# Query-projection weight preparation moved ahead of the end of the last differential head pair, on ScalarE, VectorE and TensorE

A Trainium2 kernel in raw Bass, reviewed for correctness before it was run.

## The reference

~~~python
import math
import jax, jax.numpy as jnp
from jax import lax
import numpy as np
D_MODEL = 2048
BATCH = 1
SEQ = 256
DEPTH = 1
MIX_WIDTH = D_MODEL
DIFF_WIDTH = MIX_WIDTH // 2
MLA_WIDTH = MIX_WIDTH - DIFF_WIDTH
DH_DIFF = 64
DV_DIFF = 2 * DH_DIFF
H_DIFF = DIFF_WIDTH // DV_DIFF
QK_NOPE = 128
QK_ROPE = 64
QK_HEAD = QK_NOPE + QK_ROPE
V_MLA = 128
H_MLA = MLA_WIDTH // V_MLA
Q_LORA = 512
KV_LORA = 256
ROPE_THETA = 10000.0
D_FF = ((8 * D_MODEL + 3 * 256 - 1) // (3 * 256)) * 256
REL_BUCKETS = 32
REL_MAX_DIST = 128
Q_BLOCK = 128
EPS = 1e-6
Q_DIFF_COLS = H_DIFF * 2 * DH_DIFF
K_DIFF_COLS = H_DIFF * 2 * DH_DIFF
V_DIFF_COLS = H_DIFF * DV_DIFF
IN_COLS = Q_DIFF_COLS + K_DIFF_COLS + V_DIFF_COLS + Q_LORA + KV_LORA + QK_ROPE
def rms_norm(x, g):
    xf = x.astype(jnp.float32)
    y = xf * lax.rsqrt(jnp.mean(xf * xf, axis=-1, keepdims=True) + EPS)
    return (y * g.astype(jnp.float32)).astype(x.dtype)
def t5_bucket(rel):
    nb = REL_BUCKETS // 2
    max_exact = nb // 2
    base = jnp.where(rel > 0, nb, 0)
    n = jnp.abs(rel)
    nf = jnp.maximum(n, 1).astype(jnp.float32)
    large = max_exact + (jnp.log(nf / max_exact) / math.log(REL_MAX_DIST / max_exact)
                         * (nb - max_exact)).astype(jnp.int32)
    large = jnp.minimum(large, nb - 1)
    return base + jnp.where(n < max_exact, n, large)
def rope_tables(seq):
    pos = jnp.arange(seq, dtype=jnp.float32)
    inv = 1.0 / (ROPE_THETA ** (jnp.arange(0, QK_ROPE, 2, dtype=jnp.float32) / QK_ROPE))
    ang = pos[:, None] * inv[None, :]
    return jnp.cos(ang)[:, None, :], jnp.sin(ang)[:, None, :]
def rope_tail(x, cos, sin):
    nope, pe = x[..., :QK_NOPE], x[..., QK_NOPE:]
    half = QK_ROPE // 2
    x1, x2 = pe[..., :half], pe[..., half:]
    c, s = cos.astype(x.dtype), sin.astype(x.dtype)
    return jnp.concatenate([nope, x1 * c - x2 * s, x2 * c + x1 * s], axis=-1)
def to_blocks(t):
    b, s = t.shape[:2]
    return jnp.moveaxis(t.reshape(b, s // Q_BLOCK, Q_BLOCK, *t.shape[2:]), 1, 0)
def from_blocks(t):
    t = jnp.moveaxis(t, 0, 1)
    return t.reshape(t.shape[0], t.shape[1] * t.shape[2], *t.shape[3:])
def differential_attention(q, k, v, lam, rel_bias):
    s = q.shape[1]
    scale = DH_DIFF ** -0.5
    k_pos = jnp.arange(s, dtype=jnp.int32)
    lam32 = lam.astype(jnp.float32)
    def block(args):
        q_blk, i = args
        logits = jnp.einsum('bqhcd,bkhcd->bchqk', q_blk, k).astype(jnp.float32) * scale
        q_pos = i * Q_BLOCK + jnp.arange(Q_BLOCK, dtype=jnp.int32)
        bias = rel_bias[t5_bucket(k_pos[None, :] - q_pos[:, None])]
        logits = logits + jnp.transpose(bias, (2, 0, 1)).astype(jnp.float32)
        p = jax.nn.softmax(logits, axis=-1)
        a = (p[:, 0] - lam32 * p[:, 1]).astype(v.dtype)
        return jnp.einsum('bhqk,bkhe->bqhe', a, v)
    out = lax.map(block, (to_blocks(q), jnp.arange(s // Q_BLOCK, dtype=jnp.int32)))
    return from_blocks(out)
def latent_attention(q, k, v):
    scale = QK_HEAD ** -0.5
    def block(q_blk):
        logits = jnp.einsum('bqhd,bkhd->bhqk', q_blk, k).astype(jnp.float32) * scale
        p = jax.nn.softmax(logits, axis=-1).astype(v.dtype)
        return jnp.einsum('bhqk,bkhd->bqhd', p, v)
    return from_blocks(lax.map(block, to_blocks(q)))
def first_inputs(seed: int = 0) -> dict:
    key = jax.random.key(seed)
    ks = jax.random.split(key, 24)
    f32 = jnp.float32
    L = DEPTH
    def w(k, shape, fan_in, scale=1.0):
        return jax.random.normal(k, shape, f32) * (scale * fan_in ** -0.5)
    def gain(k, shape):
        return 1.0 + 0.02 * jax.random.normal(k, shape, f32)
    return {
        "x": jax.random.normal(ks[0], (BATCH, SEQ, D_MODEL), f32),
        "c": jax.random.normal(ks[1], (BATCH, D_MODEL), f32),
        "rel_bias": 0.5 * jax.random.normal(ks[2], (REL_BUCKETS, H_DIFF), f32),
        "w_ada": w(ks[3], (L, D_MODEL, 6 * D_MODEL), D_MODEL, 0.5),
        "b_ada": 0.1 * jax.random.normal(ks[4], (L, 6 * D_MODEL), f32),
        "g_norm1": gain(ks[5], (L, D_MODEL)),
        "w_in": w(ks[6], (L, D_MODEL, IN_COLS), D_MODEL),
        "g_q_diff": gain(ks[7], (L, DH_DIFF)),
        "g_k_diff": gain(ks[8], (L, DH_DIFF)),
        "lambda_vecs": 0.1 * jax.random.normal(ks[9], (L, 4, DH_DIFF), f32),
        "g_subln": gain(ks[10], (L, DV_DIFF)),
        "g_q_a": gain(ks[11], (L, Q_LORA)),
        "w_q_b": w(ks[12], (L, Q_LORA, H_MLA * QK_HEAD), Q_LORA),
        "g_kv_a": gain(ks[13], (L, KV_LORA)),
        "w_kv_b": w(ks[14], (L, KV_LORA, H_MLA * (QK_NOPE + V_MLA)), KV_LORA),
        "g_q_mla": gain(ks[15], (L, QK_HEAD)),
        "g_k_mla": gain(ks[16], (L, QK_HEAD)),
        "w_out": w(ks[17], (L, MIX_WIDTH, D_MODEL), MIX_WIDTH),
        "g_norm2": gain(ks[18], (L, D_MODEL)),
        "w_gate": w(ks[19], (L, D_MODEL, D_FF), D_MODEL),
        "w_up": w(ks[20], (L, D_MODEL, D_FF), D_MODEL),
        "w_down": w(ks[21], (L, D_FF, D_MODEL), D_FF),
    }
def first_block(x, c, rel_bias, w_ada, b_ada, g_norm1, w_in, g_q_diff, g_k_diff, lambda_vecs,
              g_subln, g_q_a, w_q_b, g_kv_a, w_kv_b, g_q_mla, g_k_mla, w_out,
              g_norm2, w_gate, w_up, w_down):
    b, s, _ = x.shape
    cos, sin = rope_tables(s)
    c_act = jax.nn.silu(c)
    for l in range(DEPTH):
        lambda_init = 0.8 - 0.6 * math.exp(-0.3 * l)
        mod = c_act @ w_ada[l] + b_ada[l]
        sh1, sc1, gt1, sh2, sc2, gt2 = [m[:, None, :] for m in jnp.split(mod, 6, axis=-1)]
        h = rms_norm(x, g_norm1[l]) * (1 + sc1) + sh1
        proj = h @ w_in[l]
        o = 0
        q_d = proj[..., o:o + Q_DIFF_COLS].reshape(b, s, H_DIFF, 2, DH_DIFF); o += Q_DIFF_COLS
        k_d = proj[..., o:o + K_DIFF_COLS].reshape(b, s, H_DIFF, 2, DH_DIFF); o += K_DIFF_COLS
        v_d = proj[..., o:o + V_DIFF_COLS].reshape(b, s, H_DIFF, DV_DIFF); o += V_DIFF_COLS
        cq = proj[..., o:o + Q_LORA]; o += Q_LORA
        ckv = proj[..., o:o + KV_LORA]; o += KV_LORA
        k_pe = proj[..., o:o + QK_ROPE]
        lv = lambda_vecs[l]
        lam = (jnp.exp(jnp.sum(lv[0] * lv[1])) - jnp.exp(jnp.sum(lv[2] * lv[3]))
               + lambda_init)
        q_d = rms_norm(q_d, g_q_diff[l])
        k_d = rms_norm(k_d, g_k_diff[l])
        a_out = differential_attention(q_d, k_d, v_d, lam, rel_bias)
        a_out = (rms_norm(a_out, g_subln[l]) * (1.0 - lambda_init)).reshape(b, s, DIFF_WIDTH)
        q_m = (rms_norm(cq, g_q_a[l]) @ w_q_b[l]).reshape(b, s, H_MLA, QK_HEAD)
        kv = (rms_norm(ckv, g_kv_a[l]) @ w_kv_b[l]).reshape(b, s, H_MLA, QK_NOPE + V_MLA)
        k_nope, v_m = kv[..., :QK_NOPE], kv[..., QK_NOPE:]
        k_m = jnp.concatenate(
            [k_nope, jnp.broadcast_to(k_pe[:, :, None, :], (b, s, H_MLA, QK_ROPE))], axis=-1)
        q_m = rope_tail(rms_norm(q_m, g_q_mla[l]), cos, sin)
        k_m = rope_tail(rms_norm(k_m, g_k_mla[l]), cos, sin)
        b_out = latent_attention(q_m, k_m, v_m).reshape(b, s, MLA_WIDTH)
        mix = jnp.concatenate([a_out, b_out], axis=-1) @ w_out[l]
        x = x + gt1 * mix
        h2 = rms_norm(x, g_norm2[l]) * (1 + sc2) + sh2
        ffn = (jax.nn.silu(h2 @ w_gate[l]) * (h2 @ w_up[l])) @ w_down[l]
        x = x + gt2 * ffn
    return x
N_MEM = 256
BRANCH_W = 1024
N_BRANCH = 3
CHUNK = 128
SG_GROUPS = 8
SG_GROUP_W = BRANCH_W // SG_GROUPS
SSM_GROUP_W = 16
SSM_GROUPS = BRANCH_W // SSM_GROUP_W
SSM_STATE = 64
XA_HEADS = 4
XA_HEAD_DIM = BRANCH_W // XA_HEADS
N_IN = 7 * BRANCH_W + N_BRANCH * D_MODEL
DT_MIN = 1e-3
DT_MAX = 1e-1
EIG_CLIP = 1e-4
def rms_norm_2(x, g):
    xf = x.astype(jnp.float32)
    y = xf * lax.rsqrt(jnp.mean(xf * xf, axis=-1, keepdims=True) + EPS)
    return (y * g.astype(jnp.float32)).astype(x.dtype)
def layer_norm(x, g, b):
    xf = x.astype(jnp.float32)
    mu = jnp.mean(xf, axis=-1, keepdims=True)
    xc = xf - mu
    y = xc * lax.rsqrt(jnp.mean(xc * xc, axis=-1, keepdims=True) + EPS)
    return (y * g.astype(jnp.float32) + b.astype(jnp.float32)).astype(x.dtype)
def spatial_gating(u, v, ln_g, ln_b, w_s, b_s):
    bsz, seq, _ = v.shape
    n_chunks = seq // CHUNK
    vn = layer_norm(v, ln_g, ln_b).reshape(bsz, n_chunks, CHUNK, SG_GROUPS, SG_GROUP_W)
    causal = jnp.tril(jnp.ones((CHUNK, CHUNK), dtype=bool))
    w = jnp.where(causal[None], w_s, 0).astype(vn.dtype)
    z = jnp.einsum('gts,bcsgd->bctgd', w, vn) + b_s.T[None, None, :, :, None].astype(vn.dtype)
    return u * z.reshape(bsz, seq, BRANCH_W)
def s5_branch(u, a_re, a_im, log_dt, b_re, b_im, c_re, c_im, d, glu_w, glu_b):
    bsz, seq, _ = u.shape
    f32 = jnp.float32
    uf = u.astype(f32).reshape(bsz, seq, SSM_GROUPS, SSM_GROUP_W)
    lam = lax.complex(jnp.minimum(a_re.astype(f32), -EIG_CLIP), a_im.astype(f32))
    dt = jnp.exp(log_dt.astype(f32))[:, None]
    lam_bar = jnp.exp(lam * dt)
    b_mat = lax.complex(b_re.astype(f32), b_im.astype(f32))
    b_bar = ((lam_bar - 1) / lam)[:, :, None] * b_mat
    c_mat = lax.complex(c_re.astype(f32), c_im.astype(f32))
    bu = jnp.einsum('bsgh,gph->bsgp', uf.astype(jnp.complex64), b_bar)
    a_el = jnp.broadcast_to(lam_bar, bu.shape)
    def combine(left, right):
        a_l, s_l = left
        a_r, s_r = right
        return a_r * a_l, a_r * s_l + s_r
    _, states = lax.associative_scan(combine, (a_el, bu), axis=1)
    y = jnp.einsum('bsgp,ghp->bsgh', states, c_mat).real + d.astype(f32) * uf
    y = jax.nn.gelu(y.reshape(bsz, seq, BRANCH_W)).astype(u.dtype)
    return y * jax.nn.sigmoid(y @ glu_w + glu_b)
def memory_cross_attention(q, mem_n, w_k, w_v):
    bsz, seq, _ = q.shape
    n_mem = mem_n.shape[1]
    qh = q.reshape(bsz, seq, XA_HEADS, XA_HEAD_DIM)
    k = (mem_n @ w_k).reshape(bsz, n_mem, XA_HEADS, XA_HEAD_DIM)
    v = (mem_n @ w_v).reshape(bsz, n_mem, XA_HEADS, XA_HEAD_DIM)
    scores = jnp.einsum('bshd,bmhd->bhsm', qh, k).astype(jnp.float32) * (XA_HEAD_DIM ** -0.5)
    p = jax.nn.softmax(scores, axis=-1).astype(v.dtype)
    o = jnp.einsum('bhsm,bmhd->bshd', p, v)
    return o.reshape(bsz, seq, BRANCH_W)
def hybrid_layer(x, mem, pre_g, post_g, mem_g, w_in, sg_ln_g, sg_ln_b, sg_w, sg_b,
                 a_re, a_im, log_dt, b_re, b_im, c_re, c_im, d, glu_w, glu_b,
                 xa_wk, xa_wv, w_branch, w_out):
    bsz, seq, _ = x.shape
    h = rms_norm_2(x, pre_g)
    proj = h @ w_in
    splits = [BRANCH_W * i for i in range(1, 8)]
    a_u, a_v, a_g, b_x, b_g, x_q, x_g, gate_logits = jnp.split(proj, splits, axis=-1)
    y_a = spatial_gating(a_u, a_v, sg_ln_g, sg_ln_b, sg_w, sg_b) * jax.nn.silu(a_g)
    y_b = s5_branch(b_x, a_re, a_im, log_dt, b_re, b_im, c_re, c_im, d, glu_w, glu_b) * jax.nn.silu(b_g)
    y_x = memory_cross_attention(x_q, rms_norm_2(mem, mem_g), xa_wk, xa_wv) * jax.nn.silu(x_g)
    ys = jnp.stack([y_a, y_b, y_x], axis=2)
    branch = jnp.einsum('bsnc,ncd->bsnd', ys, w_branch)
    gates = jax.nn.sigmoid(gate_logits.reshape(bsz, seq, N_BRANCH, D_MODEL))
    merged = jnp.sum(gates * branch, axis=2)
    out = merged @ w_out
    return x + rms_norm_2(out, post_g)
def second_inputs(seed: int = 0) -> dict:
    key = jax.random.key(seed)
    ks = jax.random.split(key, 26)
    f32 = jnp.float32
    def nrm(k, shape, scale):
        return jax.random.normal(k, shape, f32) * scale
    L, D, W = DEPTH, D_MODEL, BRANCH_W
    G, H, P = SSM_GROUPS, SSM_GROUP_W, SSM_STATE
    x = nrm(ks[0], (BATCH, SEQ, D), 1.0)
    mem = nrm(ks[1], (BATCH, N_MEM, D), 1.0)
    pre_norm_g = 1.0 + nrm(ks[2], (L, D), 0.05)
    post_norm_g = 1.0 + nrm(ks[3], (L, D), 0.05)
    mem_norm_g = 1.0 + nrm(ks[4], (L, D), 0.05)
    w_in = nrm(ks[5], (L, D, N_IN), D ** -0.5)
    sg_ln_g = 1.0 + nrm(ks[6], (L, W), 0.05)
    sg_ln_b = nrm(ks[7], (L, W), 0.01)
    sg_w = nrm(ks[8], (L, SG_GROUPS, CHUNK, CHUNK), 0.5 * CHUNK ** -0.5)
    sg_b = 1.0 + nrm(ks[9], (L, SG_GROUPS, CHUNK), 0.1)
    ssm_a_re = -0.5 + nrm(ks[10], (L, G, P), 0.01)
    ssm_a_im = jnp.broadcast_to(math.pi * jnp.arange(P, dtype=f32), (L, G, P))
    ssm_log_dt = jax.random.uniform(ks[11], (L, G), f32, math.log(DT_MIN), math.log(DT_MAX))
    ssm_b_re = nrm(ks[12], (L, G, P, H), (2 * H) ** -0.5)
    ssm_b_im = nrm(ks[13], (L, G, P, H), (2 * H) ** -0.5)
    ssm_c_re = nrm(ks[14], (L, G, H, P), P ** -0.5)
    ssm_c_im = nrm(ks[15], (L, G, H, P), P ** -0.5)
    ssm_d = nrm(ks[16], (L, G, H), 0.5)
    glu_w = nrm(ks[17], (L, W, W), W ** -0.5)
    glu_b = nrm(ks[18], (L, W), 0.01)
    xa_wk = nrm(ks[19], (L, D, W), D ** -0.5)
    xa_wv = nrm(ks[20], (L, D, W), D ** -0.5)
    w_branch = nrm(ks[21], (L, N_BRANCH, W, D), W ** -0.5)
    w_out = nrm(ks[22], (L, D, D), D ** -0.5)
    return {'x': x, 'mem': mem, 'pre_norm_g': pre_norm_g, 'post_norm_g': post_norm_g,
            'mem_norm_g': mem_norm_g, 'w_in': w_in, 'sg_ln_g': sg_ln_g, 'sg_ln_b': sg_ln_b,
            'sg_w': sg_w, 'sg_b': sg_b, 'ssm_a_re': ssm_a_re, 'ssm_a_im': ssm_a_im,
            'ssm_log_dt': ssm_log_dt, 'ssm_b_re': ssm_b_re, 'ssm_b_im': ssm_b_im,
            'ssm_c_re': ssm_c_re, 'ssm_c_im': ssm_c_im, 'ssm_d': ssm_d, 'glu_w': glu_w,
            'glu_b': glu_b, 'xa_wk': xa_wk, 'xa_wv': xa_wv, 'w_branch': w_branch, 'w_out': w_out}
def second_block(x, mem, pre_norm_g, post_norm_g, mem_norm_g, w_in, sg_ln_g, sg_ln_b, sg_w, sg_b,
              ssm_a_re, ssm_a_im, ssm_log_dt, ssm_b_re, ssm_b_im, ssm_c_re, ssm_c_im, ssm_d,
              glu_w, glu_b, xa_wk, xa_wv, w_branch, w_out):
    for l in range(DEPTH):
        x = hybrid_layer(x, mem, pre_norm_g[l], post_norm_g[l], mem_norm_g[l], w_in[l],
                         sg_ln_g[l], sg_ln_b[l], sg_w[l], sg_b[l],
                         ssm_a_re[l], ssm_a_im[l], ssm_log_dt[l], ssm_b_re[l], ssm_b_im[l],
                         ssm_c_re[l], ssm_c_im[l], ssm_d[l], glu_w[l], glu_b[l],
                         xa_wk[l], xa_wv[l], w_branch[l], w_out[l])
    return x
def setup_inputs(seed=0):
    out = dict(first_inputs(seed))
    for name, value in second_inputs(seed + 1).items():
        if name != "x":
            out[name + "_2"] = value
    return out
def reference(
    x, c, rel_bias, w_ada, b_ada, g_norm1, w_in, g_q_diff, g_k_diff, lambda_vecs, g_subln,
    g_q_a, w_q_b, g_kv_a, w_kv_b, g_q_mla, g_k_mla, w_out, g_norm2, w_gate, w_up, w_down, mem_2,
    pre_norm_g_2, post_norm_g_2, mem_norm_g_2, w_in_2, sg_ln_g_2, sg_ln_b_2, sg_w_2, sg_b_2,
    ssm_a_re_2, ssm_a_im_2, ssm_log_dt_2, ssm_b_re_2, ssm_b_im_2, ssm_c_re_2, ssm_c_im_2,
    ssm_d_2, glu_w_2, glu_b_2, xa_wk_2, xa_wv_2, w_branch_2, w_out_2,
):
    x = first_block(
        x, c, rel_bias, w_ada, b_ada, g_norm1, w_in, g_q_diff, g_k_diff, lambda_vecs, g_subln,
        g_q_a, w_q_b, g_kv_a, w_kv_b, g_q_mla, g_k_mla, w_out, g_norm2, w_gate, w_up, w_down,
    )
    return second_block(
        x, mem_2, pre_norm_g_2, post_norm_g_2, mem_norm_g_2, w_in_2, sg_ln_g_2, sg_ln_b_2,
        sg_w_2, sg_b_2, ssm_a_re_2, ssm_a_im_2, ssm_log_dt_2, ssm_b_re_2, ssm_b_im_2,
        ssm_c_re_2, ssm_c_im_2, ssm_d_2, glu_w_2, glu_b_2, xa_wk_2, xa_wv_2, w_branch_2,
        w_out_2,
    )
_drawn_inputs = setup_inputs
def setup_inputs(seed=0):
    import zlib
    import numpy as np
    out = dict(_drawn_inputs(seed))
    spreads = {}
    factors = {'g_norm1': 8.0,
     'g_q_diff': 8.0,
     'g_k_diff': 8.0,
     'lambda_vecs': 8.0,
     'g_subln': 23.774,
     'g_q_a': 8.0,
     'g_kv_a': 8.0,
     'g_q_mla': 8.0,
     'g_k_mla': 8.0,
     'g_norm2': 7.068,
     'mem_norm_g_2': 41.711,
     'sg_ln_g_2': 42.456,
     'sg_ln_b_2': 64.0,
     'ssm_a_re_2': 64.0,
     'ssm_a_im_2': 26.352,
     'ssm_log_dt_2': 27.616,
     'ssm_b_re_2': 35.032,
     'ssm_b_im_2': 37.008,
     'ssm_c_re_2': 36.416,
     'ssm_c_im_2': 37.72,
     'glu_w_2': 27.0,
     'glu_b_2': 64.0,
     'pre_norm_g_2': 4.963,
     'post_norm_g_2': 8.0,
     'sg_w_2': 2.723,
     'sg_b_2': 8.0,
     'ssm_d_2': 8.0}
    for name, (base, spread) in spreads.items():
        noise = np.random.default_rng([zlib.crc32(name.encode()), seed]).standard_normal(out[name].shape)
        drawn = base * np.exp(spread * noise) if base else spread * noise
        out[name] = __import__('jax').numpy.asarray(drawn.astype(out[name].dtype))
    for name, factor in factors.items():
        out[name] = (out[name] * factor).astype(out[name].dtype)
    return out
~~~

## The kernel before

This version passed the check below.

Parts that the change does not touch are left out, as marked.

~~~python
from contextlib import ExitStack, contextmanager
import numpy as np
import concourse.bass as bass
from concourse import mybir
F32 = mybir.dt.float32
F32R = mybir.dt.float32r
ALU = mybir.AluOpType
ACT = mybir.ActivationFunctionType
AXX = mybir.AxisListType.X
P = 128
SEQ = 256
TT = SEQ // P
D = 2048
KD = D // P
W = 512
EPS = 1e-6
HD = 8
FF = 5632
IN1 = 3904
BW = 1024
IN2 = 7 * BW + 3 * D
SLOTS = 4
RING = 4
AW = 2 * W
LAMBDA_INIT = 0.2
SC_DIFF = 64 ** -0.5
SC_MLA = 192 ** -0.5
SC_X = 256 ** -0.5
TWO_PI = (6.28125, 1.9350051879882812e-03, 3.0199159819568e-07)
ROUND = 12582912.0
ROWS = {}
# ... lines 32 to 37 left out
NROWS = _at
WIDE_ROWS = {"c": "c", "g_norm1": "g_norm1", "g_norm2": "g_norm2", "mem_g": "mem_norm_g_2", "pre_g": "pre_norm_g_2"}
ROW_DMAS = len(ROWS) - len(WIDE_ROWS) + 2
SMALL_DMAS = 8
# ... lines 42 to 46 left out
C_Q = ("gaga", "gaga", "gg")
IN_ORDER = (6, 7, 0, 1, 2, 3, 4, 5)
# ... lines 49 to 52 left out
D_SEGS = ("gggggggg", "gbgbgbgbgbgbgbgb", "ggggbbgbgbbgbg", "gbgbgbgbgbgbgg")
RING_AGAIN = {8: 4, 9: 20}
BY_RING = 7
QUARTERS = 4
TAU = 64
PHASE_BLOCKS = SEQ // TAU
LEAD = 4
DOWN2 = 40
MEM_UNITS = 4 * (D // 2 // P)
MEM_ORDER = "bbbbbbbb" + "gggg" + "bbg" * 24 + "bbbbbbbb" + "gggg" + "bbbb"
MEM_SUMS = {9: 0, 17: 1, 25: 2}
DOWN1_END = 64 + 10 + 32 + 6 * 16 + 4 * 12
XG_END, BR0_END, BR2_END, GLU_END, F_END, OUT_END = 112, 160, 208, 216, 264, 296
TILES = (["bx0", "bx1", "bx2", "bx3", "B0", "B1", "B2", "B3", "C0", "C1", "C2", "C3", "G0", "G1", "z0", "z1", "z2", "z3",
# ... lines 67 to 69 left out
TILE = {name: k for k, name in enumerate(TILES)}
LINKS = {('pool', 'diff'): 2}
def in_width(b):
    return W if b < 7 else IN1 - 7 * W
class Place:
    SERIES = ("raw", "ring", "fold", "unit", "block", "chunk", "ada", "head", "norm", "tanh", "high", "link")
# ... lines 76 to 110 left out
def build(nc, t, out):
    ctx = ExitStack()
    with ctx:
        def sb(name, shape, dt=F32, stack=ctx):
            return stack.enter_context(nc.sbuf_tensor(name, shape, dt))
        def sem(name):
            return ctx.enter_context(nc.semaphore(name))
# ... lines 118 to 245 left out
        psum = ctx.enter_context(nc.psum_tensor("psum", [P, 8, W], F32))
        line_dram = nc.dram_tensor("rel_line", (HD, P, W), F32, kind="Internal").ap()
        x1_dram = nc.dram_tensor("x1_kept", (P, TT * D), F32, kind="Internal").ap()
# ... lines 249 to 271 left out
        head_max, head_exp, head_mixed, head_wT, head_wT_taken = (sem("head_" + n) for n in ("max", "exp", "mixed", "wT", "wT_taken"))
        head_out, head_scaled, head_oT, head_high, head_done = (sem("head_" + n) for n in ("out", "scaled", "oT", "high", "done"))
        latent_copied, latent_squared, pe_ready = sem("latent_copied"), sem("latent_squared"), sem("pe_ready")
        x1_in, x1_set, xn_set, x1_out, x1_block, x1_squared = (sem(n) for n in ("x1_in", "x1_set", "xn_set", "x1_out", "x1_block", "x1_squared"))
# ... lines 276 to 296 left out
        def _(sp):
# ... lines 298 to 352 left out
            for b in range(3):
                load(C_Q[b], walk("w_q_b", 0, b * W, W))
            for b in range(4):
                load("g", walk("w_kv_b", 0, b * W, W))
            load(A4 + A12)
            for b in range(4):
                if b == 1:
                    sp.wait_ge(head_done, 2 + 16)
                load(D_SEGS[b], walk("w_out", 0, b * W, W))
            for b in range(4):
# ... lines 363 to 399 left out
        def _(pe):
# ... lines 401 to 408 left out
            pe.sem_inc(ada_taken, 1)
            pe.sem_inc(head_done, 2)
            pe.sem_inc(tanh_used, 1)
            def turn(srcs, rows=P):
# ... lines 413 to 592 left out
                    last.then_inc(head_scored, 1)
            multiply(G8[:3])
            turn_first()
            multiply(G8[:2])
            score_first()
            multiply(G8[:3])
            def turn_weights(s, wgt, done, h):
                pe.wait_ge(done, h)
                for kt in range(2):
                    for i in range(TT):
                        last = pe.transpose(psum[:, 4 * s, kt * SEQ + i * P:kt * SEQ + (i + 1) * P],
                                            wgt[:, i * SEQ + kt * P:i * SEQ + (kt + 1) * P], ident[:, :])
                last.then_inc(head_wT, 1)
            def weigh(s, wT, value, h, bank):
                pe.wait_ge(head_wT_taken, h)
                pe.wait_ge(head_done, h)
                for i in range(TT):
                    for kt in range(2):
                        last = pe.matmul(psum[:, bank, i * P:(i + 1) * P], wT[:, kt * SEQ + i * P:kt * SEQ + (i + 1) * P],
                                         value(kt), start=(kt == 0), stop=(kt == 1))
                last.then_inc(head_out, 1)
            def turn_out(s, scaled, h, bank):
                pe.wait_ge(head_scaled, h)
                for i in range(TT):
                    last = pe.transpose(psum[:, bank, 256 + i * P:256 + (i + 1) * P], scaled[:, i, :], ident[:, :])
                last.then_inc(head_oT, 1)
            def turn_diff(ahead):
                for s in range(2):
                    pe.wait_ge(head_staged, pl.at("head", ahead + s + 1))
                    for j in range(4):
                        last = pe.transpose(psum[:, 4 * s, j * P:(j + 1) * P], staged[:, s, j, :], ident[:, :])
                    last.then_inc(head_turned, 1)
            def score_diff(ahead):
                for s in range(2):
                    pe.wait_ge(head_taken, pl.at("head", ahead + s + 1))
                    pe.wait_ge(head_max, pl.at("head", ahead + s - 1))
                    for c in range(2):
                        half = slice(64 * c, 64 * c + 64)
                        for a in range(TT):
                            last = pe.matmul(psum[:, 4 * s + 1 + c, a * SEQ:(a + 1) * SEQ], stT[half, s, 0, a * P:(a + 1) * P],
                                             stT[half, s, 0, SEQ:2 * SEQ], start=True, stop=True)
                    last.then_inc(head_scored, 1)
            def weigh_diff(i):
                for s in range(2):
                    turn_weights(s, lg[:, s, 0, :], head_mixed, pl.at("head", s + 1))
                for s in range(2):
                    weigh(s, stT[:, s, 1, :], lambda kt: proj[:, kt, i * 256 + 2048 + s * P:i * 256 + 2048 + (s + 1) * P],
                          pl.at("head", s + 1), 4 * s + 3)
            def turn_out_diff():
                for s in range(2):
                    turn_out(s, staged[:, s, 4:6, :], pl.at("head", s + 1), 4 * s + 3)
            def first_latent():
                begin(c_hi, c_lo, 0, 2)
                multiply(C_Q[0])
            multiply(A8)
            pe.wait_ge(pair_taken[0], (pl.n["block"] + 1) // 2 + 1)
            pe.wait_ge(chunks_taken, pl.at("chunk", 2))
            pe.wait_ge(head_max, 2)
            turn_diff(2)
            pe.wait_ge(pair_taken[1], pl.n["block"] // 2 + 1)
            score_diff(2)
            for i in range(HD // 2):
                weigh_diff(i)
                if i < HD // 2 - 2:
                    turn_diff(4)
                elif i == HD // 2 - 1:
                    first_latent()
                turn_out_diff()
                if i < HD // 2 - 2:
                    score_diff(4)
                pl.step("head", 2)
            pe.wait_ge(head_done, pl.at("head", 0))
            for b in range(1, 3):
                begin(c_hi, c_lo, 0, 2)
                multiply(C_Q[b])
            for b in range(4):
                begin(c_hi, c_lo, 4, 1)
                multiply("g")
            banks_free()
            def turn_mla(ahead):
                for s in range(2):
                    pe.wait_ge(head_staged, pl.at("head", ahead + s + 1))
                    for j in range(4):
                        last = pe.transpose(psum[:, 4 * s, j * P:(j + 1) * P], staged[:, s, j, :], ident[:, :])
                    if s:
                        for j in range(4):
                            last = pe.transpose(psum[:, 3, j * P:(j + 1) * P], staged[:, j // 2, 4 + j % 2, :], ident[:, :])
                    last.then_inc(head_turned, 1)
            def score_mla(ahead):
                for s in range(2):
                    pe.wait_ge(head_taken, pl.at("head", ahead + s + 1))
                    if ahead:
                        pe.wait_ge(head_exp, pl.at("head", ahead + s - 1))
                for a in range(TT):
                    to = [psum[:, 4 * s + 2, a * SEQ:(a + 1) * SEQ] for s in range(2)]
                    for s in range(2):
                        part = slice(64 * s, 64 * s + 64)
                        pe.matmul(to[s], turned[part, 0, a * P:(a + 1) * P], turned[part, 0, SEQ:2 * SEQ], start=True, stop=False)
                    for s in range(2):
                        last = pe.matmul(to[s], stT[:, s, 0, a * P:(a + 1) * P], stT[:, s, 0, SEQ:2 * SEQ], start=False, stop=True)
                        if a:
                            last.then_inc(head_scored, 1)
            def weigh_mla(i):
                for s in range(2):
                    turn_weights(s, lg[:, s, 0, :], head_exp, pl.at("head", s + 1))
                for s in range(2):
                    weigh(s, stT[:, s, 1, :], lambda kt: kvm[:, kt, i * 512 + s * 256 + P:i * 512 + (s + 1) * 256],
                          pl.at("head", s + 1), 4 * s + 1)
            def turn_out_mla():
                for s in range(2):
                    turn_out(s, scaled_mla[:, s, :, :], pl.at("head", s + 1), 4 * s + 1)
            def first_out():
                pe.wait_ge(head_exp, pl.at("head", 2))
                multiply(A12)
                begin(x_hi, x_lo, 0, 8)
                multiply("gg")
            turn_mla(0)
            score_mla(0)
            turn_mla(2)
            score_mla(2)
            multiply(A4)
            sum_ada()
            for i in range(HD // 2):
                weigh_mla(i)
                if i < HD // 2 - 2:
                    turn_mla(4)
                elif i == HD // 2 - 1:
                    first_out()
                turn_out_mla()
                if i < HD // 2 - 2:
                    score_mla(4)
                pl.step("head", 2)
            multiply("ggggg")
            pe.wait_ge(head_done, pl.at("head", 0))
            multiply("g")
            for b in range(1, 4):
                begin(x_hi, x_lo, 0, 8)
                multiply(D_SEGS[b])
                if b % 2:
                    sum_ada()
            def turn_hidden(n):
                pe.wait_ge(hidden_set, n)
                turn_all(hid, 4)
# ... lines 736 to 1013 left out
        def _(act):
# ... lines 1015 to 1022 left out
            act.dma_start(b_rows[:, :], t["b_ada"].rearrange("(k n) -> k n", n=P)).then_inc(wide_rows_in, 16)
            def split(seg, width=W):
                for kind in seg:
                    if kind == "g":
# ... lines 1027 to 1052 left out
            def high_and_split(hi, kinds, scale=None, shift=None):
                for k in range(0, KD, 2):
                    high(hi[:, k:k + 2, :], scale and [scale(k), scale(k + 1)], shift and [shift(k), shift(k + 1)], 4 + k // 2 % 4)
                    split(kinds)
            def skip_chunks(n):
                pl.step("chunk", n)
# ... lines 1059 to 1123 left out
            for k in range(0, KD, 2):
                high(x_hi[:, k:k + 2, :], [comb[:, 0, k + j:k + j + 1] for j in range(2)], [mod_cols[:, 0, k + j:k + j + 1] for j in range(2)],
                     4 + k // 2 % 4)
                split("g" if k < 12 else "gg" if k == 12 else "")
                if k == 6:
                    copy_mem(mem_v[:, :, W:2 * W], 3)
# ... lines 1130 to 1152 left out
                    act.wait_ge(head_turned, pl.at("head", ahead + s + 1))
                    bank = 4 * s if ahead or s else 7
                    act.activation(stT[:, s, 0, 0:SEQ], psum[:, bank, 0:SEQ], ACT.Identity, scale=col("g_q_diff"))
                    act.activation(stT[:, s, 0, SEQ:2 * SEQ], psum[:, bank, SEQ:2 * SEQ], ACT.Identity,
                                   scale=col("g_k_diff")).then_inc(head_taken, 1)
            def weights_diff(ahead):
                for s in range(2):
                    act.wait_ge(head_max, pl.at("head", ahead + s + 1))
                    for c in range(2):
                        for a in range(TT):
                            e = lg[:, s, c, a * SEQ:(a + 1) * SEQ]
                            k = 2 * c + a
                            last = act.activation(e, e, ACT.Exp, bias=small[:, s, k:k + 1], accum_out=small[:, s, 4 + k:5 + k])
                    last.then_inc(head_exp, 1)
            act.wait_ge(line_out, 16)
            for n in range(1, 8):
                width = in_width(IN_ORDER[n])
                split(S0, width)
                copy_out(cols_of(IN_ORDER[n - 1]), 4, in_width(IN_ORDER[n - 1]))
                if n == 2:
                    evicted()
                    act.wait_ge(ssm_cols_set, 1)
                    square_latent()
                if n == 4:
                    high_latent(0)
                    high_latent(2)
                if n == 6:
                    evicted()
                    square_heads(0)
                    split("gg", width)
                    square_heads(1)
                    split("gg", width)
                    continue
                if n == 7:
                    split("gg", width)
                    begin_diff(0)
                    split("gg", width)
                    weights_diff(0)
                    continue
                split(S0, width)
                if n == 4:
                    high_latent(4)
            copy_out(cols_of(IN_ORDER[7]), 0)
            pl.step("norm", 4)
            all_multiplied()
            def square_out():
                for s in range(2):
                    take_weights(s, stT[:, s, 1, :], pl.at("head", s + 1))
                for s in range(2):
                    act.wait_ge(head_out, pl.at("head", s + 1))
                    for a in range(TT):
                        last = act.activation(staged[:, s, 4 + a, :], psum[:, 4 * s + 3, a * P:(a + 1) * P], ACT.Square,
                                              scale=P ** -0.5, accum_out=stats[:, 5 + s, a:a + 1])
                    last.then_inc(norm_asked, 1)
            def high_diff(i):
                for s in range(2):
                    act.wait_ge(head_oT, pl.at("head", s + 1))
                    pl.link(act.activation(turned[:, s, 0:SEQ], psum[:, 4 * s + 3, 256:512], ACT.Identity, scale=comb[:, 2, 0:1]))
                    act.activation(x_hi[:, i * 2 + s:i * 2 + s + 1, :], turned[:, s, 0:SEQ].unsqueeze(1), ACT.Copy).then_inc(head_high, 1)
            split(A8)
            begin_diff(2)
            for i in range(HD // 2 - 1):
                square_out()
                weights_diff(2)
                high_diff(i)
                if i < HD // 2 - 2:
                    begin_diff(4)
                pl.step("head", 2)
                pl.step("norm", 2)
            split(C_Q[0])
            square_out()
            high_diff(HD // 2 - 1)
            pl.step("head", 2)
            pl.step("norm", 2)
            act.wait_ge(head_done, pl.at("head", 2))
            def square_q(half):
                evicted()
                for a in range(TT):
                    cut = slice(half * 768, (half + 1) * 768)
                    act.activation(squares[:, a, cut], qm[:, a, cut], ACT.Square).then_inc(latent_squared, 1)
                pl.step("norm")
            def square_k(half):
                evicted()
                for a in range(TT):
                    k = kvm[:, a, half * 1024:(half + 1) * 1024].rearrange("p (h n) -> p h n", n=256)[:, :, 0:P]
                    act.activation(lg[:, a, half, :].rearrange("p (h n) -> p h n", n=P), k, ACT.Square).then_inc(latent_squared, 1)
                pl.step("norm")
            for b in range(1, 3):
                split(C_Q[b])
                copy_out(proj[:, :, (b - 1) * W:b * W], 2)
            square_q(0)
            split("g")
            copy_out(proj[:, :, 2 * W:3 * W], 1)
            square_q(1)
            for b in range(1, 4):
                split("g")
                copy_out(proj[:, :, (b + 2) * W:(b + 3) * W], 1)
                if b == 2:
                    square_k(0)
            copy_out(proj[:, :, 6 * W:7 * W], 0)
            square_k(1)
            def begin_mla(ahead):
                for s in range(2):
                    act.wait_ge(head_turned, pl.at("head", ahead + s + 1))
                    act.activation(stT[:, s, 0, 0:SEQ], psum[:, 4 * s, 0:SEQ], ACT.Identity, scale=col("g_q_mla"))
                    last = act.activation(stT[:, s, 0, SEQ:2 * SEQ], psum[:, 4 * s, SEQ:2 * SEQ], ACT.Identity, scale=col("g_k_mla"))
                    if s:
                        last = act.activation(turned[:, 0, :], psum[:, 3, :], ACT.Copy)
                    last.then_inc(head_taken, 1)
            def weights_mla(ahead):
                for s in range(2):
                    act.wait_ge(head_max, pl.at("head", ahead + s + 1))
                    for a in range(TT):
                        last = act.activation(lg[:, s, 0, a * SEQ:(a + 1) * SEQ], psum[:, 4 * s + 2, a * SEQ:(a + 1) * SEQ], ACT.Exp,
                                              bias=small[:, s, a:a + 1], scale=SC_MLA, accum_out=small[:, s, 4 + a:5 + a])
                    last.then_inc(head_exp, 1)
            def take_weights_mla():
                for s in range(2):
                    take_weights(s, stT[:, s, 1, :], pl.at("head", s + 1))
            def high_mla(i):
                for s in range(2):
                    act.wait_ge(head_oT, pl.at("head", s + 1))
                    act.activation(x_hi[:, i * 2 + 8 + s:i * 2 + 9 + s, :], psum[:, 4 * s + 1, 256:512].unsqueeze(1),
                                   ACT.Copy).then_inc(head_high, 1)
            begin_mla(0)
            begin_mla(2)
            weights_mla(0)
            for i in range(HD // 2 - 1):
                take_weights_mla()
                weights_mla(2)
                high_mla(i)
                if i < HD // 2 - 2:
                    begin_mla(4)
                pl.step("head", 2)
            split(A4 + A12 + S0)
            take_weights_mla()
            high_mla(HD // 2 - 1)
            pl.step("head", 2)
            def square_block(b, done, to):
                act.wait_ge(x1_block, done)
                for a in range(TT):
                    last = act.activation(to[a], x1[:, a, b * W:(b + 1) * W], ACT.Square, accum_out=part_sums[:, a, b:b + 1])
                pl.link(last)
                act.sem_inc(x1_squared, 1)
            spare = [x1_spare[:, a, :] for a in range(TT)]
            for b in range(4):
                seg = D_SEGS[b]
                split("g" * (seg[:8].count("g") - (4 if b == 0 else 0)))
                if b:
                    square_block(b - 1, b, spare)
                split("g" * seg[8:].count("g"))
            pl.step("block", 4)
            square_block(3, 4, spare)
            pl.step("norm")
            all_multiplied()
            high_and_split(x_hi, "ga", lambda k: comb[:, 1, k:k + 1], lambda k: mod_cols[:, 2, k:k + 1])
            def high_hidden(at):
                for k in range(2):
                    high(f_hi[:, bass.ds(at + 2 * k, 2), :])
            def ffn_body(seg, at=None):
                split(seg + seg + S0)
                if at is not None:
                    high_hidden(at)
                    act.wait_ge(chunks_turned, pl.at("chunk", 0))
                tanh_out(hid[:, :, :], 4)
                split(S0)
            split(S0)
            tanh_out(hid[:, :, :], 4)
            split(S0)
            pl.step("block", 2)
            for b in range(3):
                ffn_body(S1, b * 4)
                pl.step("block", 2)
            with pl.loop("ffn", 2, raw=16, unit=16, block=2, chunk=2, tanh=1) as i:
                ffn_body(S0, i * 4 + 12)
                pl.step("block", 2)
            split(S0 + "gg")
            high_hidden(20)
            split("g" * 42)
            pl.step("block", 4)
            ffn_body(S0)
# ... lines 1334 to 1339 left out
            def up_to(u):
                split("g" * (first + u + LEAD - pl.n["unit"]))
            def take(name, dst):
                n = TILE[name]
# ... lines 1344 to 1546 left out
            for b in range(4):
                split("g" * max(0, first + min(F_END + 8 * b + 8 + LEAD, OUT_END) - pl.n["unit"]))
                p = pl.slot("block", 2)
                if b < 3:
# ... lines 1551 to 1563 left out
        def _(dve):
# ... lines 1565 to 1767 left out
                    stage_diff(0, 1)
                    work("gg")
                    dve.wait_ge(bias_in, 16 * TT)
                    scores_diff(0, 0, (0,))
                    work("g")
                    scores_diff(0, 0, (1,))
                    work("g")
                    continue
                if n == 2:
                    work(seg[:4], width)
                    plain([(mem_kT[:, 6:8, :].rearrange("p k t -> p (k t)"), 0, W)])
                    work(seg[4:], width)
                    continue
                work(seg[:8], width)
                if n == 3:
                    scale_latent()
                if n == 4:
                    low_all(c_hi[:, 0:4, :], c_lo[:, 0:4, :], 4, True)
                if n in (3, 5):
                    take_ada(4 + (n - 3) // 2)
                work(seg[8:], width)
                if n == 4:
                    low_all(c_hi[:, 4:6, :], c_lo[:, 4:6, :], 2, True)
            pl.step("block", 8)
            def take_out(s, h, from_turned, dst, src):
                dve.wait_ge(head_high, h)
                dve.tensor_tensor(dst, src.unsqueeze(1), from_turned, ALU.subtract).then_inc(head_done, 1)
            def mix_diff(ahead):
                for s in range(2):
                    dve.wait_ge(head_exp, pl.at("head", ahead + s + 1))
                    link(dve.reciprocal(small[:, s, 8:12], small[:, s, 4:8]))
                    link(dve.tensor_scalar(small[:, s, 10:12], small[:, s, 10:12], lam[:, 5:6], None, ALU.mult))
                    for a in range(TT):
                        e = lg[:, s, 0, a * SEQ:(a + 1) * SEQ]
                        last = dve.tensor_scalar(e, e, small[:, s, 8 + a:9 + a], None, ALU.mult)
                    link(last)
                    for a in range(TT):
                        e = lg[:, s, 0, a * SEQ:(a + 1) * SEQ]
                        last = dve.scalar_tensor_tensor(e, lg[:, s, 1, a * SEQ:(a + 1) * SEQ], small[:, s, 10 + a:11 + a], e,
                                                        ALU.mult, ALU.add)
                    last.then_inc(head_mixed, 1)
            def scale_diff():
                for s in range(2):
                    dve.wait_ge(norm_given, pl.at("norm", s + 1))
                    for a in range(TT):
                        last = dve.tensor_scalar(staged[:, s, 4 + a, :], psum[:, 4 * s + 3, a * P:(a + 1) * P],
                                                 stats[:, 5 + s, a:a + 1], None, ALU.mult)
                    last.then_inc(head_scaled, 1)
            def end_diff(i):
                for s in range(2):
                    h = slice(i * 2 + s, i * 2 + s + 1)
                    take_out(s, pl.at("head", s + 1), x_hi[:, h, :].bitcast(F32), x_lo[:, h, :], turned[:, s, 0:SEQ])
                pl.step("norm", 2)
            pl.step("norm", HD // 2)
            for s in range(2):
                stage_diff(0, s, 1)
            work("aa")
            mix_diff(0)
            for i in range(HD // 2 - 1):
                if i < HD // 2 - 2:
                    for s in range(2):
                        stage_diff(i, s, 2)
                work("a")
                scores_diff(i, 2)
                scale_diff()
                work("a")
                mix_diff(2)
                end_diff(i)
                pl.step("head", 2)
            work(C_Q[0])
            scale_diff()
            end_diff(HD // 2 - 1)
            pl.step("head", 2)
            def rotate(dst, x, tmp, cos, sin):
                lo, hi = (slice(0, 32),), (slice(32, 64),)
                at = (slice(None),) * (len(x.shape) - 1)
                x1, x2, d1, d2 = x[at + lo], x[at + hi], dst[at + lo], dst[at + hi]
                dve.tensor_tensor(d1, x1, cos, ALU.mult)
                dve.tensor_tensor(d2, x2, cos, ALU.mult)
                link(dve.tensor_tensor(tmp, x2, sin, ALU.mult))
                link(dve.tensor_tensor(d1, d1, tmp, ALU.subtract))
                link(dve.tensor_tensor(tmp, x1, sin, ALU.mult))
                link(dve.tensor_tensor(d2, d2, tmp, ALU.add))
            q4 = qm.rearrange("p a (h n) -> p a h n", n=192)[:, :, :, P:192]
            gain_q = pe_gain[:, 0:1, :].unsqueeze(1).to_broadcast([P, TT, HD // 2, 64])
            wide = [rope[:, n, :, :].unsqueeze(2).to_broadcast([P, TT, HD // 2, 32]) for n in range(2)]
            def stats_of(first, half):
                return head_stats[:, first:first + 16].rearrange("p (a h) -> p a h", a=TT)[:, :, 4 * half:4 * half + 4]
            def sum_q(half):
                dve.wait_ge(latent_squared, 2 * half + 2)
                for a in range(TT):
                    last = dve.tensor_reduce(stats_of(0, half)[:, a, :],
                                             squares[:, a, half * 768:(half + 1) * 768].rearrange("p (h n) -> p h n", n=192), AXX, ALU.add)
                last.then_inc(norm_asked, 1)
            def rotate_q(half):
                heads = slice(4 * half, 4 * half + 4)
                link(dve.tensor_tensor(q4[:, :, heads, :], q4[:, :, heads, :], gain_q, ALU.mult))
                rotate(q_pe[:, :, heads, :], q4[:, :, heads, :], rtmp[:, :, heads, :], wide[0], wide[1])
            def sum_k(half):
                dve.wait_ge(latent_squared, 4 + 2 * half + 2)
                for a in range(TT):
                    last = dve.tensor_reduce(stats_of(16, half)[:, a, :], lg[:, a, half, :].rearrange("p (h n) -> p h n", n=P), AXX, ALU.add)
                link(last)
                for a in range(TT):
                    k = stats_of(16, half)[:, a, :]
                    last = dve.tensor_scalar(k, k, head_stats[:, 32 + a:33 + a], None, ALU.add)
                last.then_inc(norm_asked, 1)
            work(C_Q[1] + C_Q[2])
            dve.wait_ge(pe_in, 32)
            sum_q(0)
            work("g")
            rotate_q(0)
            work("g")
            link(dve.tensor_tensor(k_pe[:, :, :], kpe, kpe, ALU.mult))
            link(dve.tensor_reduce(head_stats[:, 32:34], k_pe[:, :, :], AXX, ALU.add))
            link(dve.tensor_tensor(kpe, kpe, pe_gain[:, 1:2, :].to_broadcast([P, TT, 64]), ALU.mult))
            work("g")
            rotate(k_pe[:, :, :], kpe, rtmp[:, :, 0, :], rope[:, 0, :, :], rope[:, 1, :, :])
            work("g")
            pl.step("block", 7)
            sum_k(0)
            def late_heads():
                sum_q(1)
                sum_k(1)
                rotate_q(1)
            dve.wait_ge(norm_given, pl.at("norm", 2))
            pl.step("norm", 2)
            q_by = head_stats[:, 0:16].rearrange("p (a h) -> p a h", a=TT)
            k_by = head_stats[:, 16:32].rearrange("p (a h) -> p a h", a=TT)
            def finish_scores(h, s, scale):
                dve.wait_ge(head_scored, h)
                link(dve.tensor_reduce(small[:, s, 0:2], psum[:, 4 * s + 2, :].rearrange("p (a k) -> p a k", a=TT), AXX, ALU.max,
                                       negate=True))
                dve.tensor_scalar(small[:, s, 0:2], small[:, s, 0:2], scale, None, ALU.mult).then_inc(head_max, 1)
            def stage_mla(i, ahead):
                for s in range(2):
                    h = i * 2 + ahead + s
                    if s == 0 and h:
                        dve.wait_ge(head_turned, HD + h)
                    hq, hk = q_by[:, :, h:h + 1], k_by[:, :, h:h + 1]
                    dve.tensor_tensor(staged[:, s, 0:2, :], qm[:, :, 192 * h:192 * h + P], hq.to_broadcast([P, TT, P]), ALU.mult)
                    dve.tensor_tensor(staged[:, s, 2:4, :], kvm[:, :, 256 * h:256 * h + P], hk.to_broadcast([P, TT, P]), ALU.mult)
                    part = slice(64 * s, 64 * s + 64)
                    dve.tensor_tensor(staged[:, 0, 4:6, part], q_pe[:, :, h:h + 1, :].rearrange("p a h n -> p a (h n)"),
                                      hq.to_broadcast([P, TT, 64]), ALU.mult)
                    dve.tensor_tensor(staged[:, 1, 4:6, part], k_pe[:, :, :], hk.to_broadcast([P, TT, 64]),
                                      ALU.mult).then_inc(head_staged, 1)
            def max_mla(ahead):
                for s in range(2):
                    work("aa")
                    finish_scores(pl.at("head", ahead + s + 1), s, SC_MLA)
            def sums_mla(ahead):
                for s in range(2):
                    dve.wait_ge(head_exp, pl.at("head", ahead + s + 1))
                    k = 8 + (pl.n["head"] + ahead) // 2 % 2 * 2
                    link(dve.reciprocal(small[:, s, k:k + 2], small[:, s, 4:6]))
            def scale_mla():
                k = 8 + pl.n["head"] // 2 % 2 * 2
                for s in range(2):
                    dve.wait_ge(head_out, pl.at("head", s + 1))
                    for a in range(TT):
                        last = dve.tensor_scalar(scaled_mla[:, s, a, :], psum[:, 4 * s + 1, a * P:(a + 1) * P], small[:, s, k + a:k + a + 1],
                                                 None, ALU.mult)
                    last.then_inc(head_scaled, 1)
            def end_mla(i):
                for s in range(2):
                    h = slice(i * 2 + 8 + s, i * 2 + 9 + s)
                    take_out(s, pl.at("head", s + 1), x_hi[:, h, :].bitcast(F32), x_lo[:, h, :], psum[:, 4 * s + 1, 256:512])
            stage_mla(0, 0)
            stage_mla(0, 2)
            max_mla(0)
            late_heads()
            sums_mla(0)
            for i in range(HD // 2 - 1):
                if i == 0:
                    dve.wait_ge(norm_given, pl.at("norm", 2))
                    pl.step("norm", 2)
                if i < HD // 2 - 2:
                    stage_mla(i, 4)
# ... lines 1947 to 2473 left out
        def _(pool):
# ... lines 2475 to 2542 left out
            for half in range(2):
                half_root(0, half)
                half_root(16, half)
            pool.wait_ge(head_done, 2 + 16)
            pool.dma_start(x1[:, :, :], tok_view(t["x"])).then_inc(x1_in, 16)
            inverse_root(8, TT, D)
# ... lines 2549 to 2621 left out
_OUT = (1, SEQ, D)
# ... lines 2623 to 2634 left out
_FLAT = ("c", "b_ada", "g_norm1", "g_q_diff", "g_k_diff", "lambda_vecs", "g_subln", "g_q_a", "g_kv_a", "g_q_mla", "g_k_mla",
         "g_norm2", "pre_norm_g_2", "post_norm_g_2", "mem_norm_g_2", "sg_ln_g_2", "sg_ln_b_2", "sg_b_2", "ssm_log_dt_2",
         "ssm_d_2", "glu_b_2")
def kernel(**inputs):
# ... lines 2639 to 2652 left out
    for name, a in laid.items():
        arrays[f"in_{name}"] = a
        ap = nc.dram_tensor(f"in_{name}", a.shape, mybir.dt.from_np(a.dtype), kind="ExternalInput").ap()
# ... lines 2656 to 2658 left out
    out = nc.dram_tensor("out", _OUT, F32, kind="ExternalOutput").ap()
# ... lines 2660 to 2663 left out
~~~

## The change

The tail of the differential attention has ScalarE and VectorE waiting on the last head pair's transpose before they prepare the next weights. The change moves the high/low split of the second `w_q_b` block, `C_Q[1]`, in front of `high_diff` on ScalarE and `end_diff` on VectorE, so that the weights are ready while TensorE turns the last outputs. TensorE now waits explicitly for all eight differential heads before it multiplies that block, which keeps the order that the old program order gave. The amount of work and its order within each weight series are unchanged.

~~~diff
--- before.py
+++ after.py
@@ -660,9 +660,9 @@
                 turn_out_diff()
                 if i < HD // 2 - 2:
                     score_diff(4)
                 pl.step("head", 2)
-            pe.wait_ge(head_done, pl.at("head", 0))
+            pe.wait_ge(head_done, pl.at("head", 2))
             for b in range(1, 3):
                 begin(c_hi, c_lo, 0, 2)
                 multiply(C_Q[b])
             for b in range(4):
@@ -1220,8 +1220,9 @@
                 pl.step("head", 2)
                 pl.step("norm", 2)
             split(C_Q[0])
             square_out()
+            split(C_Q[1])
             high_diff(HD // 2 - 1)
             pl.step("head", 2)
             pl.step("norm", 2)
             act.wait_ge(head_done, pl.at("head", 2))
@@ -1237,9 +1238,10 @@
                     k = kvm[:, a, half * 1024:(half + 1) * 1024].rearrange("p (h n) -> p h n", n=256)[:, :, 0:P]
                     act.activation(lg[:, a, half, :].rearrange("p (h n) -> p h n", n=P), k, ACT.Square).then_inc(latent_squared, 1)
                 pl.step("norm")
             for b in range(1, 3):
-                split(C_Q[b])
+                if b == 2:
+                    split(C_Q[b])
                 copy_out(proj[:, :, (b - 1) * W:b * W], 2)
             square_q(0)
             split("g")
             copy_out(proj[:, :, 2 * W:3 * W], 1)
@@ -1835,8 +1837,9 @@
                 end_diff(i)
                 pl.step("head", 2)
             work(C_Q[0])
             scale_diff()
+            work(C_Q[1])
             end_diff(HD // 2 - 1)
             pl.step("head", 2)
             def rotate(dst, x, tmp, cos, sin):
                 lo, hi = (slice(0, 32),), (slice(32, 64),)
@@ -1871,9 +1874,9 @@
                 for a in range(TT):
                     k = stats_of(16, half)[:, a, :]
                     last = dve.tensor_scalar(k, k, head_stats[:, 32 + a:33 + a], None, ALU.add)
                 last.then_inc(norm_asked, 1)
-            work(C_Q[1] + C_Q[2])
+            work(C_Q[2])
             dve.wait_ge(pe_in, 32)
             sum_q(0)
             work("g")
             rotate_q(0)
~~~

## The check

The check is the build for the chip, then a run in the instruction-level simulator with its race detector on. The run must end, and the outputs must be finite and agree with the reference within bounds. The ways it can end:

A. it passes
B. a data race: two accesses to the same memory (SBUF, PSUM or DRAM) that nothing orders, a PSUM bank conflict among them
C. a semaphore race: a wait that different increments can meet, or an increment or clear that is not ordered with a wait and can change what the wait sees
D. deadlock or hang: instructions wait on each other for ever, whether the build finds the cycle, the simulator stops, or the run times out
E. NaN or inf turns up in an output or on the way
F. wrong values: finite, but they differ from the reference by more than the check allows
G. a read of memory that was never written or still holds another tile's data, or an access out of bounds
H. the build refuses the kernel: no space, an operand or instruction that the hardware rules do not allow, or a check of the builder such as low-precision accumulation
I. the chip stops the program with an error

## The review, before the run

**TensorE's new threshold.** The risk is an unreachable or too weak `pe.wait_ge(head_done, pl.at("head", 2))`.
- `head_done` starts at 2 from `pe.sem_inc(head_done, 2)`, and each `take_out` adds 1.
- TensorE steps "head" by 2 over four trips, so `pl.at("head", 2)` is 10.
- VectorE runs `end_diff` three times in its loop and once after it, two heads each. That gives 2 + 8 = 10, so the wait is reachable and exact.
- ScalarE already used the same value after its own four steps. The `2 + 16` waits on SP and Pool agree with the offset.

**Why the threshold had to rise.** The old value of 8 proved only six heads done. The rest came from program order: `C_Q[1]` could not be ready until ScalarE passed `high_diff` and VectorE passed `end_diff`. With the split moved ahead, 10 restores that edge. The `C_Q[1]` matmuls cannot start while ScalarE still reads `psum[:, 4 * s + 3, 256:512]`. This holds whatever banks the block pair uses, so no PSUM collision is added.

**Deadlock, the place of least trust.** The new chain runs as follows.
- TensorE waits for `end_diff`, which now follows VectorE's `work(C_Q[1])`, which needs ScalarE's `split(C_Q[1])`.
- ScalarE gets there after `square_out`, which needs `head_out` from `weigh_diff(3)`. TensorE issues that before the new wait.
- `high_diff(3)` needs `head_oT` from `turn_out_diff`, which needs `head_scaled`. VectorE's `scale_diff()` still comes before `work(C_Q[1])`.
- TensorE runs `first_latent()`, which multiplies all of `C_Q[0]`, before `turn_out_diff()` and the wait.

**Slots.** `SLOTS = 4`, and `C_Q[0]` and `C_Q[1]` hold two `g` units each, so both fit. Even with two slots, `C_Q[1]` would need only `C_Q[0]` consumed, which `first_latent` does without help from the moved code.

**Raw ring.** `C_Q[1]` has four raw items ("gaga") against `SLOTS = 4`. They need the four `C_Q[0]` items released, and `work(C_Q[0])` comes before `scale_diff`. SP's loop over `C_Q[b]` shows no head wait between blocks.

**The `a` items.** Those of `C_Q[1]` likely do not wait for a TensorE multiply. TensorE passes `multiply(A8)` before `score_diff(2)`, while VectorE has done only three `a` items when it waits for those scores. With the old version passing, TensorE cannot be waiting for them there. The modulation group appears to be 8 + 2 + 2 + 4 = 16 items, closing at `sum_ada()` after A4, so no group change falls inside the moved part. The `work` and `split` bodies are hidden, so this is inference.

**Counts.** ScalarE splits `C_Q[1]` once, since the loop now has `if b == 2: split(C_Q[b])`. VectorE's later call is cut to `work(C_Q[2])`. At `copy_out(..., 2)` for b = 1 the unit count is the same as before: two units ahead of the finished `C_Q[0]`. "head" and "norm" steps are independent of units.

**Buffers.**
- `turned` is written in `high_diff` and read in `end_diff`. ScalarE still waits for `head_done` 10 before anything later can overwrite it.
- The unit slots already coexist with `turned`: `high_and_split` interleaves both.
- They also coexist with `lg`, `stT` and `staged`: the last input block splits units between `begin_diff(0)` and `weights_diff(0)`.
- `proj` is overwritten by `copy_out` only after the same ScalarE wait, so the value columns are no longer being read.
- The raw ring was already cycled by A8 while heads were in progress, so earlier loads reach no new memory.

**Semaphores with two writers.** `norm_asked` is raised by ScalarE in `square_out` and later by VectorE in `sum_q`. The latter waits for `latent_squared`, which ScalarE raises after `square_out`. That order is untouched.

**Numerics.** No operand, dtype or reduction order changes, and no read appears ahead of its write.

The remaining doubt is a hidden Pool or helper wait that ties `C_Q[1]` to the last head pair; no visible line suggests one.

Chances: A 85%, B 5%, C 2%, D 5%, E 0.5%, F 1%, G 0.5%, H 0.5%, I 0.5%.

Forecast: A.

## The result

The version passed the check. It also gave the right result on a Trainium2 chip.

## An earlier try

An earlier version of this change failed with a data race:

~~~text
PsumBankConflict: PSUM bank conflict (core 0): Activation READ(psum) and the earlier PE WRITE(psum) both use PSUM bank 3, partitions 0-31, and nothing orders them: the earlier instruction is PE instruction #1221 and engine Activation is only synchronized with PE instructions through #1207. Two engines may not access one 2048-byte PSUM bank within the same 32-partition quadrant at the same time, reads included and whether or not their bytes overlap (here partitions 0-127 on PE and 0-127 on Activation): the bank is one single-ported RAM per partition and the hardware does not arbitrate. On trn2 the NEFF runs to completion and NRT reports TRAINIUM_NC_ERROR_TYPE_PSUM_COLLISION (NRT_EXEC_COMPLETED_WITH_ERR, code 1004), a colliding read can return corrupted data and a colliding Activation or DVE write is mostly dropped; measured for every pairing of a PE write, an Activation read or write and a DVE read or write in one block, clean across quadrants and across banks. Order the two with a semaphore wait, or put them on different banks. (neuron-cc's scheduler fences such pairs, in a pass concourse does not run; Tile serializes the accesses to each PSUM bank.)
[cut]
~~~

From that version to this one:

~~~diff
--- before.py
+++ after.py
@@ -655,19 +655,19 @@
                 weigh_diff(i)
                 if i < HD // 2 - 2:
                     turn_diff(4)
                 elif i == HD // 2 - 1:
                     first_latent()
                 turn_out_diff()
                 if i < HD // 2 - 2:
                     score_diff(4)
                 pl.step("head", 2)
-            pe.wait_ge(head_done, pl.at("head", 0))
+            pe.wait_ge(head_done, pl.at("head", 2))
             for b in range(1, 3):
                 begin(c_hi, c_lo, 0, 2)
                 multiply(C_Q[b])
             for b in range(4):
                 begin(c_hi, c_lo, 4, 1)
                 multiply("g")
             banks_free()
             def turn_mla(ahead):
                 for s in range(2):
~~~

## Which parts matter

Each of these was run through the same check:

- the change without its part at lines 664 to 664 (from `pe.wait_ge(head_done, pl.at("head", 0))`) of the kernel before: failed with a data race ("PsumBankConflict: PSUM bank conflict (core 0): Activation READ(psum) and the earlier PE WRITE(psum) both use PSUM bank 3, partitions 0-31, and nothing orders them: the earlier instruction is PE instruction #1221 and engine Activation is only synchronized with PE instructions through #1207. Two engines may not access one 2048-byte PSUM bank within the same 32-partition quadrant at the same time, reads included and whether or not their bytes overlap (here partitions 0-127 on PE and 0-127 on Activation): the bank is one single-ported RAM per partition and t")
- the change without its part at lines 1224 to 1224 (from `high_diff(HD // 2 - 1)`) of the kernel before: deadlocked ("DeadlockException: Deadlock detected! / simulate(): machine quiescent with 14 timeline(s) still parked — deadlock: /   core 0 I-12154: parked on SemWait { wait: SyncWait { sync_type: semaphore, id: 170, ant_name: Some("head_done"), wait_mode: sem_ge_imm, wait_value: Some(10), wait_reg: None }, receive_overhead_ns: 4 }")
- the change without its part at lines 1241 to 1241 (from `split(C_Q[b])`) of the kernel before: deadlocked ("DeadlockException: Deadlock detected! / simulate(): machine quiescent with 24 timeline(s) still parked — deadlock: /   core 0 I-12184: parked on SemWait { wait: SyncWait { sync_type: semaphore, id: 112, ant_name: Some("units_multiplied"), wait_mode: sem_ge_imm, wait_value: Some(76), wait_reg: None }, receive_overhead_ns: 8 }")

## Why

The change removes an ordering that came free from program order and replaces it with a semaphore value. Three variants were run with a part left out, and each failed.

**PSUM bank 3 (the raised wait).** In `high_diff`, ScalarE reads `psum[:, 4 * s + 3, 256:512]`, which is bank 3 for s = 0 and bank 7 for s = 1. Before the change, ScalarE split `C_Q[1]` only after `high_diff(HD // 2 - 1)`. TensorE therefore could not multiply those units before the read, although its own wait proved only part of that.
- `head_done` starts at 2 and gains 1 per head.
- After four steps of 2, `pl.at("head", 0)` is 8, which means six heads done. `pl.at("head", 2)` is 10, which means all eight. The value 10 also appears in the tool text of the second variant.

With the split moved ahead, the free ordering is gone. The chain is now `high_diff` on ScalarE, then `head_high`, then `take_out` on VectorE with `.then_inc(head_done, 1)`, then TensorE's wait for 10, then `multiply(C_Q[b])`.

The earlier try and the first left-out run are this change with the old threshold. Both report `PsumBankConflict` on bank 3, an Activation read against an earlier PE write, with Activation synchronized only through #1207. By the code, the visible read that fits is `high_diff` with s = 0, and the write that fits lies in `C_Q[1]`. After the bank 3 transposes, `turn_out_diff` writes only bank 7, and the next TensorE work is that block. The instruction numbers themselves were not counted out.

**VectorE's place in the chain (the ScalarE split).** On VectorE, `work(C_Q[1])` now stands before `end_diff(HD // 2 - 1)`, which gives the last two `head_done` increments. On ScalarE, `split(C_Q[1])` must stand before `act.wait_ge(head_done, pl.at("head", 2))`.

Without the inserted split, ScalarE's next split is `C_Q[2]`, behind that wait. ScalarE waits at 10. VectorE holds the missing increments but, by the order of the calls, is stuck earlier, in `work(C_Q[1])`, for units that ScalarE has not split; the body of `work` is not printed and the tool text does not name VectorE, so this step is inference. The tool shows a wait on `head_done` for 10. TensorE's wait has the same value, so the printed instruction may be either engine's. By the code, leaving the split at its old place in the loop while moving VectorE's part would close the same cycle (not run).

**TensorE's own progress.** `first_latent()` and `turn_out_diff()` precede the new wait, and `scale_diff()` precedes `work(C_Q[1])`. Everything the last pair needs from TensorE is therefore issued before TensorE waits. Placing `work(C_Q[1])` before `scale_diff()` is another order and was not run.

**Unit counts.** The guard `if b == 2:` keeps ScalarE from splitting `C_Q[1]` twice. Without it the run deadlocked, with a wait on `units_multiplied` for 76. Two extra units put ScalarE's later splits two ahead of its `copy_out` calls. The likely cycle is a wait on ScalarE that stands in front of a copy TensorE needs before it can multiply further. The bodies of `split` and `copy_out` are not printed, and neither is the engine that waits, so this part is inference. VectorE's matching cut to `work(C_Q[2])` was not tested separately.

**Not settled.** The exact banks of each block pair, and whether the `a` items of `C_Q[1]` wait for anything on TensorE, lie in lines left out. The pass shows that they close no cycle and raise no reported conflict here.

## On a chip

The version also gave the right result on a Trainium2 chip. The PSUM page of the Trainium skill says two engines collide when they access the same bank and quadrant at the same time, so a right result there could come from timing alone and is weaker evidence for the bank 3 ordering than the simulator's race check together with the chain through `head_done`. Nothing shown says how many runs or inputs the chip saw.

## The review in hindsight

The review was right, and the deciding step is under "Why the threshold had to rise". It saw that the old value of 8 "proved only six heads done" and that "The rest came from program order". It then named the exact access at stake, ScalarE's read of `psum[:, 4 * s + 3, 256:512]`. The earlier try failed with that kind of conflict on bank 3, which is what the expression gives for s = 0.

The deadlock section also covered the right edge: VectorE's `end_diff` after `work(C_Q[1])`, which needs ScalarE's split. The run without the inserted split deadlocked on `head_done` at 10. The line "ScalarE splits `C_Q[1]` once" closed the place where the third variant failed.

Its argument on the `a` items is marked as inference and was not tested on its own; the pass is consistent with it. No real flaw shows.

## What to carry to other kernels

When work moves ahead of a step on one engine, list the orderings that other engines drew from the old program order. Here a semaphore wait that had been too weak, but harmless, had to rise from 8 to 10 to keep a PSUM bank from being written while ScalarE still had to read it. When two engines handle the same unit in turn, move both sides together and remove the old call. One side's call missing, or a unit handled twice on one side, ended in a deadlock in the runs above.
